# A change to a kernel

A Trainium2 kernel in Tile. Each change is traced through the code before it is run; then its result is given, and at the end why.

## The inputs

From the reference program:

~~~python
D_MODEL = 2048
BATCH = 1
SEQ = 256
DEPTH = 1
S5_WIDTH = D_MODEL // 2
S5_GROUP = 16
S5_GROUPS = S5_WIDTH // S5_GROUP
S5_STATE = 64
S5_DT_MIN = 0.001
S5_DT_MAX = 0.1
DN_HEADS = 8
DN_DK = 128
DN_DV = 128
DN_QK_WIDTH = DN_HEADS * DN_DK
DN_V_WIDTH = DN_HEADS * DN_DV
DN_CONV = 4
DN_CHUNK = 64
DN_DT_MIN = 0.001
DN_DT_MAX = 0.1
FFN_DIM = 5632
FFN_CONV = 3
NORM_EPS = 1e-6
OFF_U = S5_WIDTH
OFF_QKV = OFF_U + 2 * DN_QK_WIDTH + DN_V_WIDTH
OFF_Z = OFF_QKV + DN_V_WIDTH
OFF_BETA = OFF_Z + DN_HEADS
OFF_ALPHA = OFF_BETA + DN_HEADS
OFF_GS = OFF_ALPHA + D_MODEL
N_IN = OFF_GS + D_MODEL
SPLITS = [OFF_U, OFF_QKV, OFF_Z, OFF_BETA, OFF_ALPHA, OFF_GS]
D_MIX = D_MODEL
D_POOL = D_MIX // 2
POOL_WINDOWS = (2, 4, 8, 16)
N_POOL_GROUPS = len(POOL_WINDOWS)
POOL_GROUP_DIM = D_POOL // N_POOL_GROUPS
D_GLA = D_MIX - D_POOL
GLA_HEADS = 4
GLA_DV = D_GLA // GLA_HEADS
GLA_DK_TOTAL = D_GLA // 2
GLA_DK = GLA_DK_TOTAL // GLA_HEADS
GLA_GATE_RANK = 16
CHUNK = 64
D_FF = 5632
def setup_inputs(seed=0):
    out = dict(first_inputs(seed))
    for name, value in second_inputs(seed + 1).items():
        if name != "x":
            out[name + "_2"] = value
    return out
def setup_inputs(seed=0):
    import zlib
    import numpy as np
    out = dict(_drawn_inputs(seed))
    spreads = {}
    factors = {'mix_norm_w': 3.553,
     's5_log_dt': 32.184,
     's5_a_re': 64.0,
     's5_a_im': 32.008,
     's5_b_re': 44.0,
     's5_b_im': 46.04,
     's5_c_re': 44.688,
     's5_c_im': 45.016,
     'dn_norm_w': 7.213,
     'ffn_norm_w': 3.218,
     'ffn1_norm_2': 3.116,
     'b_alpha_2': 8.0,
     'gla_norm_2': 22.491,
     'ffn2_norm_2': 8.0,
     'final_norm_2': 8.491,
     'pool_scale_2': 3.169}
    for name, (base, spread) in spreads.items():
        noise = np.random.default_rng([zlib.crc32(name.encode()), seed]).standard_normal(out[name].shape)
        drawn = base * np.exp(spread * noise) if base else spread * noise
        out[name] = __import__('jax').numpy.asarray(drawn.astype(out[name].dtype))
    for name, factor in factors.items():
        out[name] = (out[name] * factor).astype(out[name].dtype)
    return out
~~~

## The kernel

This version passes the check below. Parts that the changes do not touch are left out, as marked.

~~~python
import itertools
import math
from contextlib import ExitStack
import numpy as np
import concourse.bass as bass
import concourse.tile as tile
from concourse import mybir
from concourse._compat import with_exitstack
F32 = mybir.dt.float32
F32R = mybir.dt.float32r
I32 = mybir.dt.int32
AF = mybir.ActivationFunctionType
ALU = mybir.AluOpType
PSUM = bass.MemoryType.PSUM
P = 128
T = 256
D = 2048
KT = D // P
EPS = 1e-6
HEADS = 8
FT = 44
NS = 32
PC = {}
# ... lines 24 to 32 left out
NPC = _n
CC = {}
# ... lines 35 to 38 left out
NCC = _n
NC1 = P
@with_exitstack
def tile_kernel(ctx: ExitStack, tc: tile.TileContext, A, out):
    nc = tc.nc
    act, dve, pe, pool_e, sp = nc.scalar, nc.vector, nc.tensor, nc.gpsimd, nc.sync
    const = ctx.enter_context(tc.tile_pool(name="const", bufs=1))
    wp = ctx.enter_context(tc.tile_pool(name="wp", bufs=3))
    hp = ctx.enter_context(tc.tile_pool(name="hp", bufs=2))
    xp = ctx.enter_context(tc.tile_pool(name="xp", bufs=1))
    ev = ctx.enter_context(tc.tile_pool(name="ev", bufs=2))
    pg = ctx.enter_context(tc.tile_pool(name="pg", bufs=4, space=PSUM))
    px = ctx.enter_context(tc.tile_pool(name="px", bufs=4, space=PSUM))
    side_full = [False]
    def bank():
        if side_full[0]:
            return pg.tile([P, 512], F32, tag="pt", name="side2")
        return px.tile([P, 512], F32, tag="side", name="side")
    def v3(ap, b):
        return ap.rearrange("p (a b) -> p a b", b=b)
    prm = const.tile([P, NPC], F32, name="prm")
    def quarter(q, name, keep=None):
        t = xp.tile([P, 4, T], F32, tag=f"x{q}", name=f"{name}{q}")
        if keep is not None:
            keep.append(t)
        return [t[:, i, :] for i in range(4)]
    def load_w(src, n=1024):
        raw = wp.tile([P, n], F32, tag="wr", bufs=4, name="wr")
        sp.dma_start(out=raw, in_=src)
        return raw
    x0, xq0 = [], []
    for q in range(4):
        t = xp.tile([P, 4, T], F32, tag=f"x{q}", name=f"x{q}")
        sp.dma_start(out=t, in_=A["x"][q])
        x0 += [t[:, i, :] for i in range(4)]
        xq0.append(t)
        if q == 0:
            sp.dma_start(out=prm[:, :KT], in_=A["prm"][:, :KT])
            raw0 = [load_w(A["w_u"][i]) for i in range(2)]
    sp.dma_start(out=prm[:, KT:], in_=A["prm"][:, KT:])
    def par(name, i=0, n=1):
        o, _ = PC[name]
        return prm[:, o + i : o + i + n]
    ones_mean = const.tile([P, P], F32, name="ones_mean")
    pool_e.memset(ones_mean, 1.0 / D)
    ones = const.tile([P, P], F32, name="ones")
    pool_e.memset(ones, 1.0)
    epst = const.tile([P, 2], F32, name="epst")
    pool_e.memset(epst[:, 0:1], EPS)
    pool_e.memset(epst[:, 1:2], EPS * EPS * P)
    warm = const.tile([P, 2], F32, name="warm")
    act.activation(warm, epst, AF.Sqrt)
    ident = const.tile([P, P], F32, name="ident")
    sp.dma_start(out=ident, in_=A["ident"])
    def split_w(src, n=1024):
        return split_raw(load_w(src, n), n)
    def split_raw(raw, n=1024):
        hi = wp.tile([P, n], F32R, tag="wh", bufs=3, name="wh")
        lo = wp.tile([P, n], F32R, tag="wl", bufs=3, name="wl")
        with tc.high_priority(offset=600):
            act.copy(out=hi, in_=raw)
            dve.tensor_tensor(out=lo, in0=raw, in1=hi.bitcast(F32), op=ALU.subtract)
        return hi, lo
    def split_x(dst, src):
        act.copy(out=dst[:, 0, :], in_=src)
        dve.tensor_tensor(out=dst[:, 1, :], in0=src, in1=dst[:, 0, :].bitcast(F32), op=ALU.subtract)
    def mm3(ps, wh, wl, xt, first, last):
        pe.matmul(ps, wl, xt[:, 0, :], start=first, stop=False)
        pe.matmul(ps, wh, xt[:, 1, :], start=False, stop=False)
        pe.matmul(ps, wh, xt[:, 0, :], start=False, stop=last)
    slices = [0]
    pend = []
    def flush():
        while pend:
            pend.pop(0)()
    def gemm(srcs, xts):
        ps = pg.tile([P, T], F32, tag="pt", name="pt")
        n = len(xts)
        k = 0
        for s in srcs:
            hi, lo = split_w(s)
            h3, l3 = v3(hi, P), v3(lo, P)
            for j in range(8):
                mm3(ps, h3[:, j, :], l3[:, j, :], xts[k], k == 0, k == n - 1)
# ... lines 123 to 126 left out
    def gemm2(srcs, xts):
        ps = pg.tile([P, 2, T], F32, tag="pt", name="pt2")
        n = len(xts)
        k = 0
        for s in srcs:
            hi, lo = s if isinstance(s, tuple) else [v3(a, P) for a in split_w(s)]
            for j in range(min(8, n - k)):
                pe.matmul(ps.rearrange("p a b -> p (a b)"), hi[:, j, :], xts[k].rearrange("p a b -> p (a b)"),
                          start=k == 0, stop=False, skip_group_check=True)
                pe.matmul(ps[:, 0, :], lo[:, j, :], xts[k][:, 0, :], start=False, stop=k == n - 1,
                          skip_group_check=True)
                k += 1
# ... lines 139 to 143 left out
    def gemm_t(srcs, xts):
        pss = []
        for _ in gemm_tg(pss, srcs, xts):
            pass
        return pss
    def gemm_tg(pss, srcs, xts):
        pss += [pg.tile([P, 512], F32, tag="pt", name="ptt") for _ in range(2)]
        n = len(xts)
        k = 0
        for s in srcs:
            hi, lo = (v3(a, 512) for a in split_w(s))
            for j in range(2):
                for t in range(2):
                    sl = slice(P * t, P * t + P)
                    xh, xl = xts[k][:, 0, sl], xts[k][:, 1, sl]
                    pe.matmul(pss[t], xh, hi[:, j, :], start=k == 0, stop=False)
                    pe.matmul(pss[t], xh, lo[:, j, :], start=False, stop=False)
                    pe.matmul(pss[t], xl, hi[:, j, :], start=False, stop=k == n - 1)
                k += 1
                if k == n // 2:
                    flush()
                if slices[0]:
                    pump(slices[0] / 4)
            yield
    def gemm_halves(srcs, xts):
        held = [None] * len(srcs)
        for t in range(2):
            ps = pg.tile([P, 512], F32, tag="pt", name="ptt")
# ... lines 172 to 182 left out
    def low_half(ps, scale=1.0):
        t = ev.tile([P, T], F32, tag="e0", bufs=3, name="lowh")
        act.activation(t, ps[:, 1, :], AF.Copy, scale=scale)
        return t
    def join(o, ps):
        add(o, ps[:, 0, :], low_half(ps))
    def gemm_f32(raws, xs):
        ps = pg.tile([P, T], F32, tag="pt", name="pt")
        for i, raw in enumerate(raws):
            r3 = v3(raw, P)
            for j in range(8):
                k = 8 * i + j
                pe.matmul(ps, r3[:, j, :], xs[k], start=k == 0, stop=k == len(xs) - 1)
        return ps
    def newton(r, s, t):
        dve.reciprocal(out=r, in_=r)
        mul(t, s, r)
        mul(t, t, r)
        ts(t, t, -0.5, ALU.mult, 1.5, ALU.add)
    def rstd_of(ps):
        r = ev.tile([P, T], F32, tag="rstd", bufs=2, name="rstd")
        a = ev.tile([P, T], F32, tag="e0", bufs=3, name="ra")
        b = ev.tile([P, T], F32, tag="e1", bufs=3, name="rb")
        ts(a, ps[:, :T], EPS, ALU.add)
        act.activation(r, ps[:, :T], AF.Sqrt, bias=epst[:, 0:1])
        newton(r, a, b)
        mul(r, r, b)
        return r
    def rstd_cols(nrm, pre=None, half=slice(0, 2)):
        c = ev2.tile([P, 4, 2], F32, tag="rc", bufs=3, name="rc")
# ... lines 213 to 227 left out
    def spread(o):
        rd = ev2.tile([P, 2, P], F32, tag="rdg", bufs=1, name="rdg")
        for t in range(2):
            ts(rd[:, t, :], ident, o[:, t : t + 1], ALU.mult)
        pb = bank()
        pe.matmul(pb[:, :T], ones, rd.rearrange("p a b -> p (a b)"), start=True, stop=True)
        b = ev.tile([P, T], F32, tag="rstd", bufs=2, name="rstd")
        act.copy(out=b, in_=pb[:, :T])
        return b
    class Norm:
        def __init__(self):
            self.ss = None
        def add(self, q, t, xk):
            if self.ss is None:
                self.ss = ev2.tile([P, 4, 2], F32, tag="ss", bufs=3, name="ss")
            junk = ev2.tile([P, 512], F32, tag="sq", bufs=1, name="sq")
            act.activation(junk, xk, AF.Square, accum_out=self.ss[:, q, t : t + 1])
            if (q, t) == (2, 1):
                act.activation(warm, self.ss[:, 2, :], AF.Sqrt)
        def rstd(self):
            return spread(rstd_cols(self))
    def norm_block(k, xk, gain):
        g = par(gain, k)
        h = hp.tile([P, 2, T], F32R, tag=f"h{k}", name=f"h{k}")
        act.activation(h[:, 0, :], xk, AF.Copy, scale=g)
        dve.scalar_tensor_tensor(out=h[:, 1, :], in0=xk, scalar=g, in1=h[:, 0, :].bitcast(F32),
                                 op0=ALU.mult, op1=ALU.subtract)
        return h
    def turn(q, gain, hs):
        for i in range(2):
            pb = v3(bank(), T)
            for j in range(2):
                for t in range(2):
                    f = P * (2 * i + j)
                    pe.transpose(pb[:, j, P * t : P * t + P], xt[q][:, t, f : f + P], ident)
            for j in range(2):
                k = 4 * q + 2 * i + j
                hs[k] = norm_block(k, pb[:, j, :], gain)
    def scratch(i, shape, name):
        return hp.tile(shape, F32, tag=f"h{8 + i}", name=name)
# ... lines 268 to 270 left out
    def pump(n):
        credit[0] += n
        while credit[0] >= 1.0:
            credit[0] -= 1.0
            for lane in lanes:
                while lane:
                    try:
                        next(lane[0])
                        break
                    except StopIteration:
                        lane.pop(0)
    def drain():
        while any(lanes):
            pump(1)
    def mul(o, a, b):
        dve.tensor_tensor(out=o, in0=a, in1=b, op=ALU.mult)
    def add(o, a, b):
        dve.tensor_tensor(out=o, in0=a, in1=b, op=ALU.add)
    def sub(o, a, b):
        dve.tensor_tensor(out=o, in0=a, in1=b, op=ALU.subtract)
    def ts(o, a, s1, op0, s2=None, op1=None):
        if op1 is None:
            dve.tensor_scalar(out=o, in0=a, scalar1=s1, scalar2=None, op0=op0)
        else:
            dve.tensor_scalar(out=o, in0=a, scalar1=s1, scalar2=s2, op0=op0, op1=op1)
    def stt(o, a, s, b, op0, op1):
        dve.scalar_tensor_tensor(out=o, in0=a, scalar=s, in1=b, op0=op0, op1=op1)
    MAGIC = 12582912.0
# ... lines 299 to 321 left out
        act.activation(e, e, AF.Exp, scale=-1.0)
# ... lines 323 to 331 left out
    def wsrc(name, b, n=2):
        return [A[name][n * b + i] for i in range(n)]
    mctx = ExitStack()
    mp = mctx.enter_context(tc.tile_pool(name="mp", bufs=1))
    xg = [scratch(i, [P, 2, T], "xg") for i in range(8)]
    xg = [t[:, i, :] for t in xg for i in range(2)]
    ps = bank()
    for q in range(4):
        sq = [hp.tile([P, 2, T], F32, tag=f"h{2 * q + i}", name="sq0") for i in range(2)]
# ... lines 341 to 347 left out
    u = mp.tile([P, 8, T], F32, tag="g0", name="u")
    nu = 4
    first = [gemm_f32(raw0 if b == 0 else [load_w(s) for s in wsrc("w_u", b)], xg) for b in range(nu)]
# ... lines 351 to 353 left out
    hs = []
    for k in range(KT):
        h = hp.tile([P, 2, T], F32R, tag=f"h{k}", name=f"h{k}")
# ... lines 357 to 359 left out
    def gemm_u():
        for b in range(nu, 8):
            ps = gemm(wsrc("w_u", b), hs)
            act.copy(out=u[:, b, :], in_=ps)
    ys = [None] * 8
    def put_ys(kt):
        y = hp.tile([P, 2, T], F32R, tag=f"h{kt if kt < 4 else kt + 4}", name=f"ys{kt}")
        split_x(y, u[:, kt, :])
        ys[kt] = y
    cst = mctx.enter_context(tc.tile_pool(name="cst", bufs=1))
    cs_t = [cst.tile([P, NC1], F32, name="cs_t")]
    sp.dma_start(out=cs_t[0], in_=A["cst"][:, :NC1])
    def con(name, i=0, n=P):
        o = CC[name][0] + i * P
        return cs_t[0][:, o : o + n] if o < NC1 else cs_t[1][:, o - NC1 : o - NC1 + n]
    ea = cst.tile([P, 8], F32, name="ea")
    s5ctx = ExitStack()
    sp_ = s5ctx.enter_context(tc.tile_pool(name="s5", bufs=2))
    def s5():
# ... lines 379 to 381 left out
        def tmp(dt=F32, w=NS):
            i = cnt[0]
            cnt[0] += 1
            t = pts[i // 12][:, cw * (i % 12) : cw * (i % 12) + w]
            return t if dt is F32 else t.bitcast(dt)
# ... lines 387 to 394 left out
        mag = cst.tile([P, NS], F32, name="mag")
# ... lines 396 to 426 left out
        t1, t2 = tmp(), tmp()
# ... lines 428 to 455 left out
        pw = cst.tile([P, 3, 8, NS], F32, name="pw")
        def unit(l, cc, ss):
            mul(t1, cc, cc)
            mul(t2, ss, ss)
            add(t1, t1, t2)
            ts(t1, t1, -0.5, ALU.mult, 1.5, ALU.add)
            mul(pw[:, 0, l, :], cc, t1)
            mul(pw[:, 1, l, :], ss, t1)
            ts(pw[:, 2, l, :], pw[:, 1, l, :], -1.0, ALU.mult)
# ... lines 465 to 474 left out
        cc_ = mp.tile([P, NS, 2, 32], F32, tag="z", name="cmat")
        sp.dma_start(out=cc_, in_=A["s5_c"])
        w = mp.tile([P, 2, NS, 32], F32, tag="g1", name="wsm")
# ... lines 478 to 505 left out
        for kt in range(8):
            xa = [scratch(j, [P, 2, T], "xa") for j in range(4)]
            xb = [scratch(4 + j, [P, 2, T], "xb") for j in range(4)]
            for j in range(4):
                s_ = 4 * kt + j
                bm = sp_.tile([P, 2, P], F32, tag="bm", bufs=2, name="bm")
# ... lines 512 to 516 left out
                wt = sp_.tile([P, 2, T], F32, tag="wt", name="wt")
                act.copy(out=wt[:, :, 0:32], in_=w[:, :, s_, :])
                for l in range(5, 8):
                    n_ = 1 << l
                    tm = sp_.tile([P, 2, P], F32, tag="tm", name="tm")
# ... lines 522 to 529 left out
                t1, t2 = (hp.tile([P, 2, T], F32, tag=f"h{i}", name="t12") for i in (3 * (j % 2), 1))
# ... lines 531 to 535 left out
                zz = hp.tile([P, 2, T], F32, tag="h2", name="zz")
# ... lines 537 to 545 left out
            cneg = sp_.tile([P, 4, 32], F32, tag="cneg", bufs=1, name="cneg")
# ... lines 547 to 560 left out
    def conv(ps, rstd, taps, n, dst):
        e = ps
        if rstd is not None:
            e = cpool[0].tile([P, T], F32, tag="e3", bufs=2, name="ce")
            join(e, ps)
            mul(e, e, rstd)
        act.activation(dst, e, AF.Copy, scale=taps(n - 1))
        for i in range(1, n):
            stt(dst[:, i:], e[:, : T - i], taps(n - 1 - i), dst[:, i:], ALU.mult, ALU.add)
    slices[0] = 2
    qk, vv = [], []
    for hd in range(HEADS):
        t = mp.tile([P, 2, T], F32, tag=f"qk{hd}", name=f"qk{hd}")
        v = mp.tile([P, T], F32, tag=f"v{hd}", name=f"v{hd}")
# ... lines 575 to 583 left out
    raw = wp.tile([P, KT * 16], F32, tag="wr", bufs=4, name="wba")
    sp.dma_start(out=raw, in_=A["w_ba"])
    bh = wp.tile([P, KT * 16], F32R, tag="wh", bufs=3, name="wbah")
    bl = wp.tile([P, KT * 16], F32R, tag="wl", bufs=3, name="wbal")
    act.copy(out=bh, in_=raw)
    sub(bl, raw, bh.bitcast(F32))
    ps = pg.tile([P, T], F32, tag="pt", name="pt")
    for k in range(KT):
        mm3(ps[:16, :], v3(bh, 16)[:, k, :], v3(bl, 16)[:, k, :], hs[k], k == 0, k == KT - 1)
    ba = cst.tile([16, T], F32, name="ba")
    act.copy(out=ba, in_=ps[:16, :])
    beta = cst.tile([P, 2, 8], F32, name="beta")
    gc = cst.tile([P, 2, 8], F32, name="gc")
    ngc = cst.tile([P, 2, 8], F32, name="ngc")
    negc = cst.tile([P, 2, 8], F32, name="negc")
    etl = cst.tile([P, 8], F32, name="etl")
    def dn_gates():
# ... lines 601 to 604 left out
        sm = cst.tile([P, 6, 2, 8], F32, name="sm")
        act.activation(beta, p3[:, :, 0:8], AF.Sigmoid)
        xa, g = sm[:, 0], sm[:, 1]
        add(xa, p3[:, :, 8:16], par("dt_bias", 0, 8).unsqueeze(1).to_broadcast([P, 2, 8]))
        cnt = [2]
        def tmp():
            cnt[0] += 1
            return sm[:, cnt[0] - 1].rearrange("p a b -> p (a b)")
# ... lines 613 to 629 left out
    def dn_conv(h0):
        for h in range(h0, h0 + 2):
            for part, t in ((0, qk[h][:, 1, :]), (1, qk[h][:, 0, :]), (2, vv[h])):
                b = 3 * h + part
                c = ev.tile([P, T], F32, tag="e1", bufs=3, name="cc")
                conv(t, None, lambda i: par("dn_conv", 4 * b + i), 4, c)
                act.activation(t, c, AF.Silu)
                yield
    lanes[1] += [dn_conv(0), dn_conv(2)]
    br = []
    for q in range(4):
        pss = gemm_t([A["w_gs"][8 * q + i] for i in range(8)], hs)
        br.append(xp.tile([P, 2, 512], F32, tag=f"x{q}", name=f"br{q}"))
        for t in range(2):
            act.activation(br[q][:, t, :], pss[t], AF.Sigmoid)
    zt = mp.tile([P, 8, T], F32, tag="zt", name="zt")
    for m in range(8):
        ps = gemm(wsrc("w_z", m), hs)
        act.activation(zt[:, m, :], ps, AF.Silu)
    gts = {}
    def gate(q):
        pss = gemm_t([A["w_gd"][8 * q + i] for i in range(8)], hs)
        for t in range(2):
            gts[q, t] = hp.tile([P, 512], F32, tag=f"h{(4, 6, 0, 2)[q] + t}", name=f"gd{q}_{t}")
            act.activation(gts[q, t], pss[t], AF.Sigmoid)
    def s5_end():
        drain()
        for kt in range(8):
            put_ys(kt)
# ... lines 659 to 663 left out
    dp = dctx.enter_context(tc.tile_pool(name="dn", bufs=1))
    cs_t.append(dp.tile([P, NCC - NC1], F32, name="cs_d"))
    sp.dma_start(out=cs_t[1], in_=A["cst"][:, NC1:])
    dsc2 = mp.tile([P, 2048], F32, tag="z", name="dsc2")
    ydn = [None] * HEADS
    mean_v = cst.tile([P, P], F32, name="mean_v")
    pool_e.memset(mean_v, 1.0 / P)
    def bc4(a):
        return a.unsqueeze(1).to_broadcast([P, 4, P])
    def dn_pair(h0):
# ... lines 674 to 678 left out
        qg = dp.tile([P, 2, P], F32, tag="qg", bufs=2, name="qg")
        ssk = dp.tile([P, 8, 4], F32, tag="ssk", bufs=2, name="ssk")
        gds = []
        for hh in range(2):
            gd = dp.tile([P, 2, P], F32, tag="gd", bufs=2, name="gd")
# ... lines 684 to 700 left out
        for hh in range(2):
# ... lines 702 to 705 left out
            for t in range(2):
                pe.matmul(kq4[:, t], qk[h][:, 0, P * t : P * t + P], qk[h][:, :, P * t : P * t + P],
                          start=True, stop=True)
                gj = dp.tile([P, P], F32, tag="junk", bufs=1, name="junk")
# ... lines 710 to 741 left out
        act.copy(out=n, in_=p4)
# ... lines 743 to 760 left out
        hd = []
# ... lines 762 to 776 left out
        def heads(mm, use, n=1):
            pu = v3(bank(), P * n)
            for k, z in enumerate(hd):
                mm(pu[:, k, :], *z)
            for k, z in enumerate(hd):
                use(pu[:, k, :], *z)
            return pu
# ... lines 784 to 802 left out
        def out_mm(o, hh, h, q, vt, sq, vn0, s1, v1, vn1):
            pe.matmul(o[:, :P], vn0, at[:, q, :], start=True, stop=True)
            pe.matmul(o[:, P:T], s1, qg[:, hh, :], start=True, stop=False)
            pe.matmul(o[:, P:T], vn1, at[:, q + 1, :], start=False, stop=True)
        def squares(o, hh, h, q, vt, sq, vn0, s1, v1, vn1):
            act.activation(sq[:, 0, :], o, AF.Square)
            act.activation(sq[:, 1, :], qk[h][:, 1, :], AF.Square, scale=P * EPS ** 0.5)
            add(sq[:, 0, :], sq[:, 0, :], sq[:, 1, :])
        po = heads(out_mm, squares, 2)
        yield
        def norm_mm(o, hh, h, q, vt, sq, *_):
            pe.matmul(o, mean_v, sq[:, 0, :], start=True, stop=True)
        def norm_out(o, hh, h, *_):
            r = dp.tile([P, T], F32, tag="rd", bufs=2, name="rd")
            act.activation(r, o, AF.Sqrt, bias=epst[:, 1:2])
            dve.reciprocal(out=r, in_=r)
            mul(r, r, po[:, hh, :])
            stt(zt[:, h, :], r, par("dn_norm"), zt[:, h, :], ALU.mult, ALU.mult)
            y = mp.tile([P, 2, T], F32R, tag=f"qk{h}", name=f"ydn{h}")
            split_x(y, zt[:, h, :])
            ydn[h] = y
        heads(norm_mm, norm_out, 2)
        yield
    dsc = [mp.tile([P, 4, 512], F32, tag=f"g{i}", name=f"dsc{i}") for i in range(2)]
# ... lines 827 to 845 left out
    def turn_mg(q):
        for i in range(2):
            pb = v3(bank(), T)
            for j in range(2):
                for t in range(2):
                    f = P * (2 * i + j)
                    pe.transpose(pb[:, j, P * t : P * t + P], br[q][:, t, f : f + P], ident)
            for j in range(2):
                m = 4 * q + 2 * i + j
                mg[m] = hp.tile([P, 2, T], F32R, tag=f"h{m}", name=f"mg{m}")
                split_x(mg[m], pb[:, j, :])
# ... lines 857 to 861 left out
        pend.append(lambda q=q: turn_mg(q))
    dctx.close()
    mctx.close()
    ev2 = ctx.enter_context(tc.tile_pool(name="ev2", bufs=2))
    def gains(stack, i):
        t = stack.enter_context(tc.tile_pool(name=f"gain{i}", bufs=1)).tile([P, 4, 512], F32, name="gb")
        sp.dma_start(out=t, in_=A["gain"][i])
        return t
    xt = []
    nrm = Norm()
    hs = [None] * KT
    for q in range(4):
        t = xp.tile([P, 2, 512], F32, tag=f"x{q}", name=f"xt{q}")
        sp.dma_start(out=t, in_=A["xt"][q])
        xt.append(t)
    def quarter_done(q, t, ps, scale, fin):
        x = xt[q][:, t, :]
        if scale == 1.0:
            add(x, ps, x)
        else:
            stt(x, ps, scale, x, ALU.mult, ALU.add)
        if fin:
            fin(q, t, x)
    def into_x(src, n, xts, scale=1.0, fin=None, gain=None, hs=None, halves=False):
        for _ in into_xg(src, n, xts, scale, fin, gain, hs, halves):
            pass
    def into_xg(src, n, xts, scale=1.0, fin=None, gain=None, hs=None, halves=False):
        for q in range(4):
            pss = []
            srcs = [src(q, i) for i in range(n)]
            if halves and q == 3:
                pss = gemm_halves(srcs, xts)
            else:
                yield from gemm_tg(pss, srcs, xts)
            for t, ps in enumerate(pss):
                quarter_done(q, t, ps, scale, fin)
            if gain:
                pend.append(lambda q=q: turn(q, gain, hs))
    into_x(lambda q, i: A["w_out"][8 * q + i], 8, mg, fin=nrm.add, gain="ffn_norm", hs=hs)
    def ffn(up, down, hs, rstd, conv_w, scale, fin, gain=None, nxt=None, before_last=None):
        with tc.tile_pool(name="hid", bufs=2) as hd:
            cpool[0] = hd
            late = [rstd]
            def turn_hidden(a, ys):
                for i in range(2):
                    pb = v3(bank(), T)
                    for j in range(2):
                        for t in range(2):
                            f = P * (2 * i + j)
                            pe.transpose(pb[:, j, P * t : P * t + P], a[t][:, f : f + P], ident)
                    y = ys[i]
                    act.copy(out=y[:, :, 0, :], in_=pb)
                    sub(y[:, :, 1, :], pb, y[:, :, 0, :].bitcast(F32))
            ys = [None] * 11
            def new_ys(g):
                ys[g] = [hd.tile([P, 2, 2, T], F32R, tag=f"hid{i}", bufs=3, name=f"hid{g}_{i}") for i in range(2)]
            def plain(g):
                a = [hd.tile([P, 512], F32, tag=f"a{t}", bufs=2, name=f"fa{t}") for t in range(2)]
                pss = []
                yield from gemm_tg(pss, [A[up][16 * g + i] for i in range(8)], hs)
                if g == 0:
                    late[0] = late[0]()
                rc = late[0]
                for t in range(2):
                    act.activation(a[t], pss[t], AF.Silu, scale=rc[:, t : t + 1])
                pss = []
                yield from gemm_tg(pss, [A[up][16 * g + 8 + i] for i in range(8)], hs)
                for t in range(2):
                    stt(a[t], pss[t], rc[:, t : t + 1], a[t], ALU.mult, ALU.mult)
                new_ys(g)
                pend.append(lambda: turn_hidden(a, ys[g]))
                pump(1)
            def down_g(c):
                drain()
                gs = (2 * c - 1, 2 * c) if c else (0,)
                tiles = [y[:, j] for g in gs for y in ys[g] for j in range(2)]
                o = 16 * c - 8 if c else 0
                n = len(tiles) // 2
                last = {"fin": fin, "gain": gain, "hs": nxt, "halves": gain is None} if c == 5 else {}
                yield from into_xg(lambda q, i: A[down][o + n * q + i], n, tiles, scale, **last)
            sx = []
            def x_sums():
                for j in range(8):
                    f = hd.tile([P, 2, T], F32, tag="g", bufs=1, name="xf")
                    s = hd.tile([P, 4, P], F32, tag="w", bufs=1, name="xs")
                    for i in range(2):
                        add(f[:, i, :], hs[j + 8 * i][:, 0, :].bitcast(F32), hs[j + 8 * i][:, 1, :].bitcast(F32))
                    add(s[:, 0, :], f[:, 0, P:], f[:, 1, P:])
                    sub(s[:, 1, :], s[:, 0, :], f[:, 0, :P])
                    sub(s[:, 2, :], f[:, 0, :P], f[:, 0, P:])
                    sub(s[:, 3, :], f[:, 1, :P], s[:, 1, :])
                    e = []
                    for i in range(2):
                        t = hp.tile([P, 2, 2, P], F32R, tag=f"h{j + 8 * i}", name=f"sx{j}_{i}")
                        act.copy(out=t[:, 0], in_=s[:, 2 * i : 2 * i + 2, :])
                        sub(t[:, 1], s[:, 2 * i : 2 * i + 2, :], t[:, 0].bitcast(F32))
                        e += [(t[:, 0, c, :], t[:, 1, c, :]) for c in range(2)]
                    sx.append(e)
                    yield
            def seven(g):
                ps = [px.tile([P, 512], F32, tag="side", name="side7") for _ in range(4)]
                def passes(ps, xa, w, first, last):
                    hi, lo = (v3(a, 512) for a in w)
                    for i in range(2):
                        xh, xl = xa(i)
                        pe.matmul(ps, xh, hi[:, i, :], start=first and i == 0, stop=False, skip_group_check=True)
                        pe.matmul(ps, xh, lo[:, i, :], start=False, stop=False, skip_group_check=True)
                        pe.matmul(ps, xl, hi[:, i, :], start=False, stop=last and i == 1, skip_group_check=True)
                def block(k2, half, tag=None):
                    src = A[up][16 * g + 8 * half + k2]
                    if tag is None:
                        return load_w(src)
                    raw = hd.tile([P, 1024], F32, tag=tag, bufs=2, name="ws")
                    sp.dma_start(out=raw, in_=src)
                    return raw
                def hx(k, t):
                    return hs[k][:, 0, P * t : P * t + P], hs[k][:, 1, P * t : P * t + P]
                t2s = []
                gs = hd.tile([P, 512], F32, tag="g", bufs=1, name="gs")
                w5 = hd.tile([P, 512], F32, tag="w", bufs=1, name="w5")
                for jj in range(4):
                    fl = dict(first=jj == 0, last=jj == 3)
                    b11, b12, b22 = block(jj, 0), block(jj, 1, "ws"), block(4 + jj, 1, "ws")
                    t1, t3 = (hd.tile([P, 1024], F32, tag="tt", bufs=2, name="tt") for _ in range(2))
                    t2 = hd.tile([P, 1024], F32, tag=f"t2_{jj}", bufs=1, name="t2")
                    t2s.append(t2)
                    w1 = split_raw(b11)
                    with tc.high_priority(offset=600):
                        sub(t1, b12, b11)
                        sub(t2, b22, t1)
                        sub(t3, b22, b12)
                    passes(ps[0], lambda i: hx(2 * jj + i, 0), w1, **fl)
                    if jj == 3:
                        act.copy(out=gs, in_=ps[0])
                    yield
                    passes(ps[1], lambda i: sx[2 * jj + i][0], split_raw(t1), **fl)
                    yield
                    passes(ps[2], lambda i: sx[2 * jj + i][1], split_raw(t2), **fl)
                    if jj == 3:
                        add(gs, ps[2], gs)
                        add(w5, ps[1], gs)
                    yield
                    passes(ps[3], lambda i: sx[2 * jj + i][2], split_raw(t3), **fl)
                    if jj == 3:
                        add(w5, ps[3], w5)
                    yield
                for jj in range(4):
                    fl = dict(first=False, last=jj == 3)
                    b21, b22 = block(4 + jj, 0), block(4 + jj, 1, "ws")
                    t4 = hd.tile([P, 1024], F32, tag="tt", bufs=2, name="tt")
                    with tc.high_priority(offset=600):
                        sub(t4, b21, t2s[jj])
                    passes(ps[0], lambda i: hx(8 + 2 * jj + i, 0), split_raw(b21), **fl)
                    yield
                    passes(ps[1], lambda i: sx[2 * jj + i][3], split_raw(b22), **fl)
                    yield
                    passes(ps[3], lambda i: hx(8 + 2 * jj + i, 1), split_raw(t4), **fl)
                    yield
                a = [hd.tile([P, 512], F32, tag=f"a{t}", bufs=2, name=f"fa{t}") for t in range(2)]
                rc = late[0]
                act.activation(a[0], ps[0], AF.Silu, scale=rc[:, 0:1])
                add(a[1], ps[3], gs)
                add(gs, ps[1], gs)
                act.activation(a[1], a[1], AF.Silu, scale=rc[:, 1:2])
                stt(a[0], gs, rc[:, 0:1], a[0], ALU.mult, ALU.mult)
                stt(a[1], w5, rc[:, 1:2], a[1], ALU.mult, ALU.mult)
                yield
                yield
                new_ys(g)
                turn_hidden(a, ys[g])
                yield
            def together(seq, sevens):
                side_full[0] = True
                a, b = (itertools.chain(*s) for s in (seq, sevens))
                for x, y in itertools.zip_longest(a, b):
                    pass
                side_full[0] = False
            def up_group(c):
                tiles = []
                for i in range(max(8 * c - 4, 0), 8 * c + 4):
                    a = ev.tile([P, T], F32, tag="e1", bufs=3, name="fa")
                    b = ev2.tile([P, T], F32, tag="e2", bufs=2, name="fb")
                    pss = [gemm2(wsrc(up, 2 * i + j), hs) for j in range(2)]
                    if i == 0:
                        late[0] = late[0]()
                    rstd = late[0]
                    for j, t in ((0, a), (1, b)):
                        ps = pss[j]
                        conv(ps, rstd, lambda q: par(conv_w, 3 * (2 * i + j) + q), 3, t)
                        if j == 0:
                            act.activation(a, a, AF.Silu)
                    mul(a, a, b)
                    y = hd.tile([P, 2, T], F32R, tag=f"hid{i % 8}", name=f"hid{i}")
                    split_x(y, a)
                    tiles.append(y)
                    pump(1)
                return tiles
            def down_group(c, tiles):
                n = len(tiles) // 2
                o = 16 * c - 8 if c else 0
                last = {"fin": fin, "gain": gain, "hs": nxt, "halves": gain is None} if c == 5 else {}
                into_x(lambda q, i: A[down][o + n * q + i], n, tiles, scale, **last)
            if conv_w is None:
                first_plain = plain(0)
                for _ in range(8):
                    next(first_plain)
                together([first_plain, plain(1), down_g(0), plain(2), down_g(1)], [x_sums(), seven(3), seven(4)])
                for c in range(2, 5):
                    together([down_g(c), plain(2 * c + 2)], [seven(2 * c + 1)])
                if before_last:
                    before_last()
                for _ in down_g(5):
                    pass
                return
# ... lines 1076 to 1086 left out
    def fin1(q, t, x):
        n1.add(q, t, x)
        mul(x, x, gb1[:, q, :])
        n2.add(q, t, x)
    ffn("f_up", "f_down", hs, nrm.rstd, "ffn_conv", 1.0, fin1, "ffn1_norm", h2)
    gstack.close()
    hs = h2
    def late1():
        c1 = rstd_cols(n1)
        c2 = rstd_cols(n2, pre=c1)
        def scale_x():
            for q in range(4):
                for t in range(2):
                    ts(xt[q][:, t, :], xt[q][:, t, :], c1[:, t : t + 1], ALU.mult)
                yield
        side.append(scale_x())
        return c2
    h3 = [None] * KT
    n3, n4, n5 = Norm(), Norm(), Norm()
    ffn("f1_up", "f1_down", hs, late1, None, 0.5, n3.add, "mix_norm_2", h3)
    hs = h3
    m2 = ExitStack()
    gp_ = m2.enter_context(tc.tile_pool(name="gla", bufs=1))
    cst2 = gp_.tile([P, NC2], F32, name="cst2")
    sp.dma_start(out=cst2, in_=A["cst2"])
    wal = gp_.tile([16, 4, P], F32, name="wal")
    sp.dma_start(out=wal, in_=A["w_alpha"])
    wpl = gp_.tile([P, 4, 2, T], F32, name="wpl")
# ... lines 1115 to 1119 left out
    mean_g = gp_.tile([P, P], F32, name="mean_g")
    pool_e.memset(mean_g, 1.0 / 256.0)
    rc = [None]
    gr = gp_.tile([16, T], F32, name="gr")
    def low_rank():
        raw = wp.tile([P, KT * 16], F32, tag="wr", bufs=4, name="wgr")
        sp.dma_start(out=raw, in_=A["w_r"])
        bh = wp.tile([P, KT * 16], F32R, tag="wh", bufs=3, name="wgrh")
        bl = wp.tile([P, KT * 16], F32R, tag="wl", bufs=3, name="wgrl")
        act.copy(out=bh, in_=raw)
        sub(bl, raw, bh.bitcast(F32))
        ps = pg.tile([P, T], F32, tag="pt", name="pt")
        for k in range(KT):
            mm3(ps[:16, :], v3(bh, 16)[:, k, :], v3(bl, 16)[:, k, :], hs[k], k == 0, k == KT - 1)
        mul(gr, ps[:16, :], rm[:16, :])
    def values(h2):
        pss = gemm_t([A["w_v"][8 * h2 + i] for i in range(8)], hs)
        if h2 == 0:
            rc[0] = rstd_cols(n3)
        vs = []
        for t in range(2):
            i = 2 * h2 + t
            v = scratch(4, [P, 512], "gvt") if i == 0 else scratch(5 + i, [P, 512], "gvt") if i < 3 \
                else gp_.tile([P, 512], F32, name="gvt3")
            act.activation(v, pss[t], AF.Copy, scale=rc[0][:, t : t + 1])
            vs.append(v)
        return vs
    def joined(t, ps, scale=1.0):
        join(t, ps)
        if scale == 1.0:
            mul(t, t, rm)
        else:
            stt(t, t, scale, rm, ALU.mult, ALU.mult)
    sg = gp_.tile([P, 8, T], F32, name="sg")
    ymix = [None] * KT
    def gla_head(hd, q, k, vt, vts):
# ... lines 1156 to 1161 left out
        def tmp():
            cnt[0] += 1
            return lg[1][:, cnt[0], :]
# ... lines 1165 to 1170 left out
        bl_ = gp_.tile([P, 8], F32, tag="bl", bufs=2, name="bl")
        ts(bl_[:, 0:4], v3(bc, 64)[:, :, 63], 0.0625, ALU.mult)
        act.activation(bl_[:, 4:8], bl_[:, 0:4], AF.Exp)
        act.activation(qd, bc, AF.Exp, scale=0.0625)
        act.activation(ki, bc, AF.Exp, scale=-0.0625)
# ... lines 1176 to 1182 left out
        qp = gp_.tile([P, 3, P], F32, tag="qp", bufs=2, name="qp")
# ... lines 1184 to 1191 left out
        ktt = gp_.tile([P, 3, P], F32, tag="ktt", bufs=2, name="ktt")
# ... lines 1193 to 1199 left out
        sc = gp_.tile([P, 2, P], F32, tag="sc", bufs=2, name="sc")
# ... lines 1201 to 1203 left out
        st = gp_.tile([P, 3, T], F32, tag="st", bufs=1, name="st")
# ... lines 1205 to 1226 left out
        r = gp_.tile([P, T], F32, tag="rg", bufs=2, name="rg")
# ... lines 1228 to 1237 left out
    for hd in range(4):
        hq = gp_.tile([P, T], F32, name=f"gq{hd}")
        hk = gp_.tile([P, T], F32, name=f"gk{hd}")
        hv = [gp_.tile([P, T], F32, name=f"gv{hd}_{f}") for f in range(2)]
# ... lines 1242 to 1248 left out
    def pool_group(g, up):
        w = 1 << g
        cur = up
        for i in range(g + 1):
            n = 1 << i
            nx = gp_.tile([P, 2, 16 + T], F32, tag="pw", bufs=2, name="pw")
# ... lines 1255 to 1257 left out
        pl = gp_.tile([P, 2, T], F32, tag="pl", bufs=1, name="pl")
# ... lines 1259 to 1261 left out
        for d in range(2):
            for c in range(2):
                pe.matmul(pp[:, d, :], wpl[:, g, c, P * d : P * d + P], pl[:, c, :], start=c == 0, stop=c == 1)
            y = hp.tile([P, 2, T], F32R, tag=f"h{2 * g + d}", name=f"yp{g}_{d}")
# ... lines 1266 to 1269 left out
    for g in range(4):
        up = gp_.tile([P, 2, 16 + T], F32, tag="up", bufs=2, name="up")
# ... lines 1272 to 1282 left out
    for m in range(8):
        y = hp.tile([P, 2, T], F32R, tag=f"h{8 + m}", name=f"yg{m}")
# ... lines 1285 to 1289 left out
    hs = h4
    gb2 = []
    def load_gb2():
        for q in range(4):
            gb2.append(scratch(q, [P, 512], "gb2"))
            sp.dma_start(out=gb2[q], in_=A["gain"][1, :, q])
# ... lines 1296 to 1312 left out
def layout(i):
    f = {k: np.asarray(v) for k, v in i.items()}
    def kn(w):
        k, n = w.shape
        a = w.reshape(k // 1024, 8, P, n // P, P).transpose(3, 0, 2, 1, 4)
        return np.ascontiguousarray(a).reshape(-1, P, 1024)
    def kt(w):
        k, n = w.shape
        a = w.reshape(k // 256, 2, P, n // 512, 512).transpose(3, 0, 2, 1, 4)
        return np.ascontiguousarray(a).reshape(-1, P, 1024)
    def vec(v):
        return v.reshape(-1, P).T
# ... lines 1325 to 1335 left out
    def blocks(w):
        return w.reshape(w.shape[0], -1, P).transpose(2, 1, 0)
    qkv = np.stack([np.arange(P) + P * (h + 8 * part) for h in range(HEADS) for part in range(3)]).reshape(-1)
    F = FT * P
# ... lines 1340 to 1342 left out
    def st(a):
        return a.reshape(NS, 2, 64).transpose(1, 2, 0).reshape(P, NS)
# ... lines 1345 to 1363 left out
    def cols(w, *parts):
        return w[:, np.concatenate([np.arange(a, b) for a, b in parts])]
# ... lines 1366 to 1369 left out
    def narrow(a):
        return np.ascontiguousarray(a.reshape(KT, P, 16).transpose(1, 0, 2)).reshape(P, KT * 16)
# ... lines 1372 to 1376 left out
    o["w_out"] = kt(f["w_out"][0])
    def down(a):
        return np.concatenate([kt(a[: 4 * P])] + [kt(a[4 * P + 1024 * c :][:1024]) for c in range(5)])
    up_t = np.stack([np.arange(512) + 512 * b + F * half for b in range(FT // 4) for half in range(2)]).reshape(-1)
# ... lines 1381 to 1398 left out
def consts2():
    c = np.zeros((P, NC2), np.float32)
    i, j = np.arange(P)[:, None], np.arange(P)[None, :]
    c[:, 0:P] = ((i <= j) & (i // 64 == j // 64)).astype(np.int32).view(np.float32)
    t = np.arange(T)
    c[:, P : P + T] = t % 64 != 0
    for g in range(4):
        c[:, P + T + g * T : P + 2 * T + g * T] = 1.0 / np.minimum(t + 1, 2 << g)
    c[:, P + 5 * T] = np.arange(P) < 64
    c[:, P + 5 * T + 1] = np.arange(P) >= 64
    return c
# ... lines 1410 to 1412 left out
    def put(name, m, k=0):
        c[:, CC[name][0] + k * P : CC[name][0] + (k + 1) * P] = m
# ... lines 1415 to 1423 left out
def kernel(**inputs):
# ... lines 1425 to 1428 left out
    aps = {n[3:]: nc.dram_tensor(n, a.shape, mybir.dt.from_np(a.dtype), kind="ExternalInput").ap()
           for n, a in arrays.items()}
    out = nc.dram_tensor("out", (2, P, D), F32, kind="ExternalOutput").ap()
# ... lines 1432 to 1437 left out
~~~

## The check

Each version is built for the chip and then run in the instruction-level simulator with its race detector on. The run must end, and the outputs must be finite and agree with the reference within bounds. A version can fail by a data race, a semaphore race, a deadlock, NaN or inf, wrong values, a read of memory that it has not written, or a refusal by the build. The simulator fills memory that was never written with NaN and refuses most reads of bytes that still belong to an earlier tile. Tile gives a tile its slot at its first write; tiles of one tag take their slots in the order in which the code first writes them, while other ready work may be reordered; a deadlock over slots is found when the kernel is built.

## Change 1, to the kernel above

~~~diff
--- before.py
+++ after.py
@@ -92,9 +92,10 @@
     sp.dma_start(out=ident, in_=A["ident"])
     def split_w(src, n=1024):
         return split_raw(load_w(src, n), n)
-    def split_raw(raw, n=1024):
-        hi = wp.tile([P, n], F32R, tag="wh", bufs=3, name="wh")
-        lo = wp.tile([P, n], F32R, tag="wl", bufs=3, name="wl")
+    def split_raw(raw, n=1024, to=None):
+        if to is None:
+            to = (wp.tile([P, n], F32R, tag="wh", bufs=3, name="wh"), wp.tile([P, n], F32R, tag="wl", bufs=3, name="wl"))
+        hi, lo = to
         with tc.high_priority(offset=600):
             act.copy(out=hi, in_=raw)
             dve.tensor_tensor(out=lo, in0=raw, in1=hi.bitcast(F32), op=ALU.subtract)
@@ -916,7 +917,7 @@
             def new_ys(g):
                 ys[g] = [hd.tile([P, 2, 2, T], F32R, tag=f"hid{i}", bufs=3, name=f"hid{g}_{i}") for i in range(2)]
             def plain(g):
-                a = [hd.tile([P, 512], F32, tag=f"a{t}", bufs=2, name=f"fa{t}") for t in range(2)]
+                a = [hd.tile([P, 512], F32, tag=f"a{t}", bufs=1, name=f"fa{t}") for t in range(2)]
                 pss = []
                 yield from gemm_tg(pss, [A[up][16 * g + i] for i in range(8)], hs)
                 if g == 0:
@@ -933,12 +934,13 @@
                 pump(1)
             def down_g(c):
                 drain()
-                gs = (2 * c - 1, 2 * c) if c else (0,)
+                gs = (2 * c, 2 * c - 1) if c else (0,)
                 tiles = [y[:, j] for g in gs for y in ys[g] for j in range(2)]
                 o = 16 * c - 8 if c else 0
                 n = len(tiles) // 2
+                swap = lambda i: (i + 2) % 4 if c else i
                 last = {"fin": fin, "gain": gain, "hs": nxt, "halves": gain is None} if c == 5 else {}
-                yield from into_xg(lambda q, i: A[down][o + n * q + i], n, tiles, scale, **last)
+                yield from into_xg(lambda q, i: A[down][o + n * q + swap(i)], n, tiles, scale, **last)
             sx = []
             def x_sums():
                 for j in range(8):
@@ -960,8 +962,9 @@
                     yield
             def seven(g):
                 ps = [px.tile([P, 512], F32, tag="side", name="side7") for _ in range(4)]
-                def passes(ps, xa, w, first, last):
-                    hi, lo = (v3(a, 512) for a in w)
+                def passes(ps, xa, raw, first, last):
+                    to = [hd.tile([P, 1024], F32R, tag=n, bufs=2, name=n) for n in ("sh", "sl")]
+                    hi, lo = (v3(a, 512) for a in split_raw(raw, to=to))
                     for i in range(2):
                         xh, xl = xa(i)
                         pe.matmul(ps, xh, hi[:, i, :], start=first and i == 0, stop=False, skip_group_check=True)
@@ -971,71 +974,79 @@
                     src = A[up][16 * g + 8 * half + k2]
                     if tag is None:
                         return load_w(src)
-                    raw = hd.tile([P, 1024], F32, tag=tag, bufs=2, name="ws")
+                    raw = hd.tile([P, 1024], F32, tag=tag, bufs=3, name="ws")
                     sp.dma_start(out=raw, in_=src)
                     return raw
+                def less(a, b):
+                    t = hd.tile([P, 1024], F32, tag="tt", bufs=2, name="tt")
+                    with tc.high_priority(offset=600):
+                        sub(t, a, b)
+                    return t
                 def hx(k, t):
-                    return hs[k][:, 0, P * t : P * t + P], hs[k][:, 1, P * t : P * t + P]
-                t2s = []
-                gs = hd.tile([P, 512], F32, tag="g", bufs=1, name="gs")
-                w5 = hd.tile([P, 512], F32, tag="w", bufs=1, name="w5")
+                    return lambda i: (hs[k + i][:, 0, P * t : P * t + P], hs[k + i][:, 1, P * t : P * t + P])
+                def sxs(j, c):
+                    return lambda i: sx[j + i][c]
+                gs, w5, w6 = (hd.tile([P, 512], F32, tag=n, bufs=1, name=n) for n in ("g", "w", "w6"))
                 for jj in range(4):
-                    fl = dict(first=jj == 0, last=jj == 3)
-                    b11, b12, b22 = block(jj, 0), block(jj, 1, "ws"), block(4 + jj, 1, "ws")
-                    t1, t3 = (hd.tile([P, 1024], F32, tag="tt", bufs=2, name="tt") for _ in range(2))
-                    t2 = hd.tile([P, 1024], F32, tag=f"t2_{jj}", bufs=1, name="t2")
-                    t2s.append(t2)
-                    w1 = split_raw(b11)
-                    with tc.high_priority(offset=600):
-                        sub(t1, b12, b11)
-                        sub(t2, b22, t1)
-                        sub(t3, b22, b12)
-                    passes(ps[0], lambda i: hx(2 * jj + i, 0), w1, **fl)
+                    j, fl = 2 * jj, dict(first=jj == 0, last=jj == 3)
+                    b11, b12 = block(jj, 0), block(jj, 1, "ws")
+                    t1 = less(b12, b11)
+                    passes(ps[0], hx(j, 0), b11, **fl)
                     if jj == 3:
-                        act.copy(out=gs, in_=ps[0])
+                        act.copy(out=w6, in_=ps[0])
                     yield
-                    passes(ps[1], lambda i: sx[2 * jj + i][0], split_raw(t1), **fl)
+                    b22 = block(4 + jj, 1, "ws")
+                    passes(ps[1], sxs(j, 0), t1, **fl)
+                    if jj == 3:
+                        add(w5, ps[1], w6)
                     yield
-                    passes(ps[2], lambda i: sx[2 * jj + i][1], split_raw(t2), **fl)
+                    b21 = block(4 + jj, 0, "ws")
+                    t2 = less(b22, t1)
+                    passes(ps[2], sxs(j, 1), t2, **fl)
                     if jj == 3:
-                        add(gs, ps[2], gs)
-                        add(w5, ps[1], gs)
+                        add(gs, ps[2], w6)
                     yield
-                    passes(ps[3], lambda i: sx[2 * jj + i][2], split_raw(t3), **fl)
+                    t4 = less(b21, t2)
+                    passes(ps[3], hx(8 + j, 1), t4, **fl)
                     if jj == 3:
-                        add(w5, ps[3], w5)
+                        add(w6, ps[3], w6)
                     yield
                 for jj in range(4):
-                    fl = dict(first=False, last=jj == 3)
-                    b21, b22 = block(4 + jj, 0), block(4 + jj, 1, "ws")
-                    t4 = hd.tile([P, 1024], F32, tag="tt", bufs=2, name="tt")
-                    with tc.high_priority(offset=600):
-                        sub(t4, b21, t2s[jj])
-                    passes(ps[0], lambda i: hx(8 + 2 * jj + i, 0), split_raw(b21), **fl)
+                    j, fl = 2 * jj, dict(first=False, last=jj == 3)
+                    passes(ps[0], hx(8 + j, 0), block(4 + jj, 0, "ws"), **fl)
                     yield
-                    passes(ps[1], lambda i: sx[2 * jj + i][3], split_raw(b22), **fl)
+                    b22 = block(4 + jj, 1, "ws")
+                    passes(ps[1], sxs(j, 3), b22, **fl)
                     yield
-                    passes(ps[3], lambda i: hx(8 + 2 * jj + i, 1), split_raw(t4), **fl)
+                    passes(ps[2], sxs(j, 2), less(b22, block(jj, 1, "ws")), **fl)
                     yield
-                a = [hd.tile([P, 512], F32, tag=f"a{t}", bufs=2, name=f"fa{t}") for t in range(2)]
                 rc = late[0]
-                act.activation(a[0], ps[0], AF.Silu, scale=rc[:, 0:1])
-                add(a[1], ps[3], gs)
+                t = hd.tile([P, 2, 512], F32, tag="tt", bufs=2, name="gates")
+                act.activation(t[:, 0], ps[0], AF.Silu, scale=rc[:, 0:1])
+                add(t[:, 1], ps[2], w6)
+                act.activation(t[:, 1], t[:, 1], AF.Silu, scale=rc[:, 1:2])
                 add(gs, ps[1], gs)
-                act.activation(a[1], a[1], AF.Silu, scale=rc[:, 1:2])
-                stt(a[0], gs, rc[:, 0:1], a[0], ALU.mult, ALU.mult)
-                stt(a[1], w5, rc[:, 1:2], a[1], ALU.mult, ALU.mult)
-                yield
+                add(w5, ps[2], w5)
+                a = gs, w5
+                for i in range(2):
+                    stt(a[i], a[i], rc[:, i : i + 1], t[:, i], ALU.mult, ALU.mult)
                 yield
                 new_ys(g)
-                turn_hidden(a, ys[g])
+                return_turn = lambda: turn_hidden(a, ys[g])
+                if g == 3:
+                    pend.append(return_turn)
+                else:
+                    after.append(return_turn)
                 yield
+            after = []
             def together(seq, sevens):
                 side_full[0] = True
                 a, b = (itertools.chain(*s) for s in (seq, sevens))
                 for x, y in itertools.zip_longest(a, b):
                     pass
                 side_full[0] = False
+                pend.extend(after)
+                after.clear()
             def up_group(c):
                 tiles = []
                 for i in range(max(8 * c - 4, 0), 8 * c + 4):
@@ -1063,11 +1074,11 @@
                 into_x(lambda q, i: A[down][o + n * q + i], n, tiles, scale, **last)
             if conv_w is None:
                 first_plain = plain(0)
-                for _ in range(8):
+                for _ in range(4):
                     next(first_plain)
                 together([first_plain, plain(1), down_g(0), plain(2), down_g(1)], [x_sums(), seven(3), seven(4)])
                 for c in range(2, 5):
-                    together([down_g(c), plain(2 * c + 2)], [seven(2 * c + 1)])
+                    together([plain(2 * c + 2), down_g(c)], [seven(2 * c + 1)])
                 if before_last:
                     before_last()
                 for _ in down_g(5):
~~~

### Trace

1. The diff, hunk by hunk.
   - `split_raw` takes optional destination tiles `to`.
   - `plain`: tags `a0` and `a1` go from 2 buffers to 1.
   - `down_g`: `gs` becomes `(2 * c, 2 * c - 1)`, and the weight index goes through `swap`.
   - `passes`: it takes a raw block and splits it into new tags `sh` and `sl` (2 × 4 KiB each).
   - `block`: `ws` goes to 3 buffers. New helpers are `less`, `hx` and `sxs`.
   - `seven`: products are reordered over `ps[0..3]`; the `t2_*` tags go, `w6` comes, and `a` becomes `gs, w5`.
   - The turn of a seven group is deferred to `pend` (g == 3) or to `after`, which `together` moves into `pend`.
   - `first_plain` is advanced 4 steps, not 8. For c = 2..4 `plain` comes before `down_g`.

2. `split_raw`: without `to` it makes the same two tiles. With `to`, `hi, lo = to` unpacks a two-element list of F32R [P, 1024] tiles. `act.copy` writes `hi` and the DVE subtract writes `lo`, both SBUF and both before the matmuls that read them. This closes at `hi, lo = (v3(a, 512) for a in split_raw(raw, to=to))`.

3. Is the new algebra right? `x_sums` gives S1 = A21+A22, S2 = S1−A11, S3 = A11−A21, S4 = A12−S2.
   - First loop: `ps[0]` = A11·B11 = P1; `ps[1]` = S1·(B12−B11) = P5; `ps[2]` = S2·(B22−T1) = P6; `ps[3]` = A22·(B21−T2) = −P4.
   - At jj = 3: `w6` = P1, `w5` = P5+P1, `gs` = P6+P1, then `w6` = P1−P4.
   - Second loop: `ps[0]` adds A12·B21, `ps[1]` adds S4·B22, `ps[2]` adds S3·(B22−B12) = P7.
   - At the end: gate 0 = P1+P2; gate 1 = P6+P7+P1−P4; `gs` = P5+P3+P6+P1; `w5` = P6+P7+P5+P1.
   
   These are the Winograd sums for C11, C21, C12 and C22. The pairing with `rc` columns 0 and 1 also matches the token halves.

4. PSUM accumulation in `seven`: each bank gets `start=True` only at jj = 0, i = 0. The mid-group reads at jj = 3 are separated from the next matmuls by Tile's tracked dependencies. The Trainium skill's PSUM page says that a matmul without `first_mm` adds where the written bit is set, and that a synchronised read in mid-group is allowed. The four side tiles lie in separate banks. Each DVE add here has one PSUM input and one SBUF input. This closes.

5. `first_plain` at 4 steps: does `x_sums` find `hs[15]`? The first `gemm_tg` has n = 16 and reaches `k == n // 2` at k = 8, in the fourth source before the fourth `yield`. `flush()` there runs the last pended `turn`, which fills `hs[12..15]`. `x_sums` starts after that yield. It closes.

6. Space in `hid`: `sh`/`sl` add 16 KiB, `ws` adds 4 and `w6` adds 2. The `t2_*` tags give back 16 and `a0`/`a1` give back 4. Growth is 2 KiB per partition; the total cannot be formed from the printed lines.

7. Does `swap` fit the new order? For c > 0 there are 8 K tiles and n = 4 weight blocks. Tiles now run group 2c first, then 2c−1. Blocks 2, 3, 0, 1 are fetched, so weights and tiles agree. For c = 0 the index is unchanged.

8. When is each `ys` written relative to `down_g`? `plain` ends with `new_ys(g)`, then `pend.append(lambda: turn_hidden(a, ys[g]))`. The tiles get no bytes until `flush()` runs. In this path the flush comes from `gemm_tg`:
   `k += 1` / `if k == n // 2: flush()`.
   A `down_g` with 8 tiles therefore flushes after tiles 0..3 have been read, so a group still pending must be second in `tiles`.

9. The last trip, c = 5: `gs` = (10, 9). `turn_hidden` for 10 was pended by `plain(10)` and flushed in `down_g(4)`. Group 9 comes from `after`, moved by `pend.extend(after)`, and is flushed at k = 4 of `down_g(5)`, before tile 4 is read. This closes at `if k == n // 2`.

10. Middle trips: in `[plain(6), down_g(2)]`, pending turn 4 is flushed inside `plain(6)` at k = 8, and `down_g(2)` reads 4 then 3. Turn 6 is flushed in `down_g(2)`, turn 5 in `plain(8)`; `down_g(3)` reads 6 then 5. `down_g(4)` reads 8 then 7 likewise. Three slots hold 3, 4, 6, then 5, 6, 8, then 7, 8, 10. These close.

11. The first trip, c = 1, keeps the sequence `[first_plain, plain(1), down_g(0), plain(2), down_g(1)]`. `plain(2)` makes its last flush at k = 8 of its second `gemm_tg`, then appends the turn of group 2. `down_g(1)` follows immediately in the chain. Its `gs` is now (2, 1), so `tiles[0]` is `ys[2][0][:, 0]`. The first matmuls, `xh, xl = xts[k][:, 0, sl], xts[k][:, 1, sl]` at k = 0, read that tile. Its only writers, `act.copy(out=y[:, :, 0, :], in_=pb)` and the `sub` after it, are traced only at k = 4.

12. Could something else flush turn 2 first? `drain()` only runs `pump`, which advances `lanes` and does not touch `pend`. The side stream in `together` runs `seven`, whose printed code appends to `pend` or `after` but never flushes. Seven(3)'s turn is appended about 37 steps into the side stream, during `plain(2)`, and is flushed there at about step 40; it does not bring turn 2 forward, since turn 2 is not yet pended. No printed line closes the question. The former order (1, 2) put group 2 second, behind the flush; the new order suits c ≥ 2 only.

13. What does the read meet? `hid0` and `hid1` of group 2 have had no first write when the matmul is traced, so the tile has no slot and no producer to depend on. Tracking yields no read-after-write edge to a write that comes later in the code. The bytes are unwritten or belong to an earlier hidden group.

14. Deferred `gs`/`w5` reuse: seven(3)'s turn is traced around step 40, while seven(4) first writes `w6` at its jj = 3 and `w5`, `gs` after it, later in the code. The slot order holds.

15. Weighing: the algebra, swap, slots and later trips close. The certain fault is `down_g(1)` reading group 2 four K tiles before `turn_hidden` writes it, on every schedule. The forecast is a read of never-written tile data; a refusal at build over the same read is a lesser possibility.

Verdict before the run: it reads memory that it has not written, or goes out of bounds (chance of passing: 4 in 100).

### Result

The version read memory that it had not written, or went out of bounds.

~~~text
RuntimeError: Attempt to read data for sbuf tensor hid2_0_16747 (id: 2734) accessed memory that's potentially conflicting with
  - hid0_0_15410 (line 918, id: 2462)
~~~

## Trying a fix

Step 11 found it: `hid2_0` is group 2's first tile, read by `down_g(1)` before its turn is traced; `hid0_0` is the group 0 tile of the same tag. Trip 1 needs order (1, 2) again, with unswapped weights; trips 2 to 5 keep the new order.

~~~diff
--- before.py
+++ after.py
@@ -935,9 +935,9 @@
             def down_g(c):
                 drain()
-                gs = (2 * c, 2 * c - 1) if c else (0,)
+                gs = (2 * c, 2 * c - 1) if c > 1 else (1, 2) if c else (0,)
                 tiles = [y[:, j] for g in gs for y in ys[g] for j in range(2)]
                 o = 16 * c - 8 if c else 0
                 n = len(tiles) // 2
-                swap = lambda i: (i + 2) % 4 if c else i
+                swap = lambda i: (i + 2) % 4 if c > 1 else i
                 last = {"fin": fin, "gain": gain, "hs": nxt, "halves": gain is None} if c == 5 else {}
                 yield from into_xg(lambda q, i: A[down][o + n * q + swap(i)], n, tiles, scale, **last)
~~~

At c = 1, tiles 0 to 3 are group 1, turned in `down_g(0)`; the flush at k = 4 writes group 2 before tile 4 reads it. Blocks 0 to 3 match that order. Group 0's slot is then free, while groups 1 and 3 hold the others. No space is added. The remaining risk is a later fault in `seven` or its deferred turns, which the run had not yet judged; none shows in the code. Chance of passing: 90 in 100.

The patched version passed the check.

The pass confirms that group 1 first, with weight blocks unswapped, lets the flush at k = 4 write group 2 before its read; the patched version was not run on a chip. The patch cures the fault and gives up only the new order at c = 1. Trips 2 to 5 and the rest of the change are kept; they passed together, so no hunk is proven alone.

## Why change 1 failed

The rule comes from `if k == n // 2`: in a `down_g` of two groups, a group still in `pend` when it begins must be second in `tiles`.

A chip would be harmed too (not run): the code issues these matmuls in the first quarter, q = 0, before the writes, so the sums would take stale values.

The trace in hindsight. Step 11 decided it. Step 1 has one slip that does not bear on the verdict: it calls `hx` a new helper, but `def hx(k, t):` was there before, and the change only makes it return a function of `i`. Recounted: after 4 advances the main stream has 12 + 16 + 8 = 36 yields before `plain(2)`; seven(3)'s turn is appended on side advance 38 and flushed at step 40, as step 12 says approximately. Step 6's net 2 KiB also holds. The first result settles step 13's either-or: the bytes belonged to an earlier group. It also settles step 15's lesser doubt, since the build did not refuse. Step 12 leans on lane set-up lines partly left out, though no printed lane generator touches `pend`. The patched version's pass bears out steps 7 to 10 for the trips that keep the new order.

To carry over. When a change reorders the operands of a loop that runs deferred writers at its midpoint, check for every trip, the first included, which operand is still pending and whether it is read before that midpoint.
